# Retuned pacing of the background adaLN modulation work across the attention-output, w_out and FFN-up phases

A Trainium2 kernel in Tile, reviewed for correctness before it was run.

## The reference

~~~python
import math
import jax, jax.numpy as jnp
from jax import lax
import numpy as np
D_MODEL = 2048
BATCH = 1
SEQ = 256
DEPTH = 1
CONV_CH = 1024
CONV_KERNEL = 31
N_HEADS = 8
HEAD_DIM = 128
ATTN_WIDTH = N_HEADS * HEAD_DIM
ROT_DIM = HEAD_DIM // 4
ROPE_THETA = 500000.0
MOBA_BLOCK = 256
MOBA_TOPK = 3
Q_CHUNK = 64
N_BRANCH = 2
D_FF = 5632
FFN_CONV = 3
LN_EPS = 1e-5
DEEPNORM_ALPHA = (2.0 * DEPTH) ** 0.25
DEEPNORM_BETA = (8.0 * DEPTH) ** -0.25
IN_SPLITS = [2 * CONV_CH,
             2 * CONV_CH + ATTN_WIDTH,
             2 * CONV_CH + 2 * ATTN_WIDTH,
             2 * CONV_CH + 3 * ATTN_WIDTH]
IN_COLS = 2 * CONV_CH + 3 * ATTN_WIDTH + N_BRANCH * D_MODEL
kernel_name = "hybrid_conformer_moba_convffn_deepnorm_adaln"
def layer_norm(x, g, b):
    xf = x.astype(jnp.float32)
    mu = xf.mean(-1, keepdims=True)
    var = jnp.square(xf - mu).mean(-1, keepdims=True)
    return ((xf - mu) * lax.rsqrt(var + LN_EPS)).astype(x.dtype) * g + b
def causal_depthwise_conv(x, w, b):
    k = w.shape[0]
    xp = jnp.pad(x, ((0, 0), (k - 1, 0), (0, 0)))
    y = lax.conv_general_dilated(xp, w[:, None, :].astype(x.dtype), window_strides=(1,), padding="VALID",
                                 dimension_numbers=("NWC", "WIO", "NWC"),
                                 feature_group_count=x.shape[-1])
    return y + b
def rope_tables(seq_len, dtype):
    pos = jnp.arange(seq_len, dtype=jnp.float32)
    inv_freq = ROPE_THETA ** (-jnp.arange(0, ROT_DIM, 2, dtype=jnp.float32) / ROT_DIM)
    ang = pos[:, None] * inv_freq[None, :]
    return jnp.cos(ang).astype(dtype), jnp.sin(ang).astype(dtype)
def apply_partial_rope(x, cos, sin):
    half = ROT_DIM // 2
    x1, x2, rest = x[..., :half], x[..., half:ROT_DIM], x[..., ROT_DIM:]
    c = cos[None, :, None, :]
    s = sin[None, :, None, :]
    return jnp.concatenate([x1 * c - x2 * s, x1 * s + x2 * c, rest], axis=-1)
def moba_attention(q, k, v):
    b, h, s, dh = q.shape
    sp = -(-s // MOBA_BLOCK) * MOBA_BLOCK
    pad = ((0, 0), (0, 0), (0, sp - s), (0, 0))
    q, k, v = jnp.pad(q, pad), jnp.pad(k, pad), jnp.pad(v, pad)
    nb = sp // MOBA_BLOCK
    ks = min(MOBA_TOPK, nb)
    kb = k.reshape(b, h, nb, MOBA_BLOCK, dh)
    vb = v.reshape(b, h, nb, MOBA_BLOCK, dh)
    k_mean = kb.astype(jnp.float32).mean(axis=3)
    gate = jnp.einsum("bhsd,bhnd->bhsn", q.astype(jnp.float32), k_mean)
    q_block = jnp.arange(sp) // MOBA_BLOCK
    fully_past = jnp.arange(nb)[None, :] < q_block[:, None]
    gate = jnp.where(fully_past, gate, -jnp.inf)
    _, sel = lax.top_k(gate, ks)
    n_chunks = sp // Q_CHUNK
    q_c = q.reshape(b, h, n_chunks, Q_CHUNK, dh).transpose(2, 0, 1, 3, 4)
    sel_c = sel.reshape(b, h, n_chunks, Q_CHUNK, ks).transpose(2, 0, 1, 3, 4)
    gather_blocks = jax.vmap(jax.vmap(lambda blocks, idx: blocks[idx]))
    scale = HEAD_DIM ** -0.5
    def chunk_attend(args):
        ci, qc, selc = args
        q_start = ci * Q_CHUNK
        blk = q_start // MOBA_BLOCK
        q_pos = q_start + jnp.arange(Q_CHUNK)
        k_sel = gather_blocks(kb, selc)
        v_sel = gather_blocks(vb, selc)
        k_own = lax.dynamic_index_in_dim(kb, blk, axis=2, keepdims=False)
        v_own = lax.dynamic_index_in_dim(vb, blk, axis=2, keepdims=False)
        s_sel = jnp.einsum("bhqd,bhqntd->bhqnt", qc, k_sel,
                           preferred_element_type=jnp.float32).reshape(b, h, Q_CHUNK, ks * MOBA_BLOCK) * scale
        s_own = jnp.einsum("bhqd,bhtd->bhqt", qc, k_own, preferred_element_type=jnp.float32) * scale
        sel_ok = jnp.repeat(jnp.arange(ks) < blk, MOBA_BLOCK)
        own_ok = (blk * MOBA_BLOCK + jnp.arange(MOBA_BLOCK))[None, :] <= q_pos[:, None]
        logits = jnp.concatenate([jnp.where(sel_ok, s_sel, -jnp.inf),
                                  jnp.where(own_ok, s_own, -jnp.inf)], axis=-1)
        p = jax.nn.softmax(logits, axis=-1).astype(v.dtype)
        p_sel = p[..., :ks * MOBA_BLOCK].reshape(b, h, Q_CHUNK, ks, MOBA_BLOCK)
        p_own = p[..., ks * MOBA_BLOCK:]
        return (jnp.einsum("bhqnt,bhqntd->bhqd", p_sel, v_sel)
                + jnp.einsum("bhqt,bhtd->bhqd", p_own, v_own))
    out = lax.map(chunk_attend, (jnp.arange(n_chunks), q_c, sel_c))
    out = out.transpose(1, 2, 0, 3, 4).reshape(b, h, sp, dh)
    return out[:, :, :s]
def token_mixer(u, cos, sin, w_in, conv_dw_w, conv_dw_b, conv_ln_g, conv_ln_b,
                w_conv_out, b_conv_out, w_attn_out, w_out):
    b, s, _ = u.shape
    proj = u @ w_in
    glu_in, q, k, v, gate_logits = jnp.split(proj, IN_SPLITS, axis=-1)
    a_lin, a_gate = jnp.split(glu_in, 2, axis=-1)
    hc = a_lin * jax.nn.sigmoid(a_gate)
    hc = causal_depthwise_conv(hc, conv_dw_w, conv_dw_b)
    hc = jax.nn.silu(layer_norm(hc, conv_ln_g, conv_ln_b))
    y_conv = hc @ w_conv_out + b_conv_out
    q = apply_partial_rope(q.reshape(b, s, N_HEADS, HEAD_DIM), cos, sin).transpose(0, 2, 1, 3)
    k = apply_partial_rope(k.reshape(b, s, N_HEADS, HEAD_DIM), cos, sin).transpose(0, 2, 1, 3)
    v = v.reshape(b, s, N_HEADS, HEAD_DIM).transpose(0, 2, 1, 3)
    o = moba_attention(q, k, v).transpose(0, 2, 1, 3).reshape(b, s, ATTN_WIDTH)
    y_attn = o @ w_attn_out
    g_conv, g_attn = jnp.split(jax.nn.sigmoid(gate_logits), N_BRANCH, axis=-1)
    return (g_conv * y_conv + g_attn * y_attn) @ w_out
def conv_ffn(u, w_up, ffn_dw_w, ffn_dw_b, w_down):
    hid = u @ w_up
    a, val = jnp.split(hid, 2, axis=-1)
    a = causal_depthwise_conv(a, ffn_dw_w, ffn_dw_b)
    return (jax.nn.silu(a) * val) @ w_down
def setup_inputs(seed: int = 0) -> dict:
    key = jax.random.key(seed)
    ks = jax.random.split(key, 24)
    f32 = jnp.float32
    L = DEPTH
    def nrm(k, shape, scale):
        return jax.random.normal(k, shape, f32) * scale
    return {
        "x": nrm(ks[0], (BATCH, SEQ, D_MODEL), 1.0),
        "c": nrm(ks[1], (BATCH, D_MODEL), 1.0),
        "w_ada": nrm(ks[2], (L, D_MODEL, 6 * D_MODEL), 0.1 * D_MODEL ** -0.5),
        "b_ada": nrm(ks[3], (L, 6 * D_MODEL), 0.02),
        "w_in": nrm(ks[4], (L, D_MODEL, IN_COLS), D_MODEL ** -0.5),
        "conv_dw_w": nrm(ks[5], (L, CONV_KERNEL, CONV_CH), CONV_KERNEL ** -0.5),
        "conv_dw_b": nrm(ks[6], (L, CONV_CH), 0.02),
        "conv_ln_g": 1.0 + nrm(ks[7], (L, CONV_CH), 0.02),
        "conv_ln_b": nrm(ks[8], (L, CONV_CH), 0.02),
        "w_conv_out": nrm(ks[9], (L, CONV_CH, D_MODEL), CONV_CH ** -0.5),
        "b_conv_out": nrm(ks[10], (L, D_MODEL), 0.02),
        "w_attn_out": nrm(ks[11], (L, ATTN_WIDTH, D_MODEL), ATTN_WIDTH ** -0.5),
        "w_out": nrm(ks[12], (L, D_MODEL, D_MODEL), D_MODEL ** -0.5 * DEEPNORM_BETA),
        "ln1_g": 1.0 + nrm(ks[13], (L, D_MODEL), 0.02),
        "ln1_b": nrm(ks[14], (L, D_MODEL), 0.02),
        "w_up": nrm(ks[15], (L, D_MODEL, 2 * D_FF), D_MODEL ** -0.5),
        "ffn_dw_w": nrm(ks[16], (L, FFN_CONV, D_FF), FFN_CONV ** -0.5),
        "ffn_dw_b": nrm(ks[17], (L, D_FF), 0.02),
        "w_down": nrm(ks[18], (L, D_FF, D_MODEL), D_FF ** -0.5 * DEEPNORM_BETA),
        "ln2_g": 1.0 + nrm(ks[19], (L, D_MODEL), 0.02),
        "ln2_b": nrm(ks[20], (L, D_MODEL), 0.02),
    }
def reference(x, c, w_ada, b_ada, w_in, conv_dw_w, conv_dw_b, conv_ln_g, conv_ln_b,
              w_conv_out, b_conv_out, w_attn_out, w_out, ln1_g, ln1_b,
              w_up, ffn_dw_w, ffn_dw_b, w_down, ln2_g, ln2_b):
    cos, sin = rope_tables(x.shape[1], x.dtype)
    c_act = jax.nn.silu(c)
    for l in range(DEPTH):
        mod = c_act @ w_ada[l] + b_ada[l]
        shift1, scale1, gate1, shift2, scale2, gate2 = jnp.split(mod[:, None, :], 6, axis=-1)
        u = x * (1 + scale1) + shift1
        y = token_mixer(u, cos, sin, w_in[l], conv_dw_w[l], conv_dw_b[l], conv_ln_g[l], conv_ln_b[l],
                        w_conv_out[l], b_conv_out[l], w_attn_out[l], w_out[l])
        x = layer_norm(DEEPNORM_ALPHA * x + (1 + gate1) * y, ln1_g[l], ln1_b[l])
        u = x * (1 + scale2) + shift2
        y = conv_ffn(u, w_up[l], ffn_dw_w[l], ffn_dw_b[l], w_down[l])
        x = layer_norm(DEEPNORM_ALPHA * x + (1 + gate2) * y, ln2_g[l], ln2_b[l])
    return x
_first_inputs = setup_inputs
def setup_inputs(seed=0):
    import zlib
    import numpy as np
    out = dict(_first_inputs(seed))
    spreads = {}
    factors = {'b_ada': 3.487,
     'conv_dw_b': 7.624,
     'conv_ln_g': 8.0,
     'conv_ln_b': 8.0,
     'b_conv_out': 8.0,
     'ffn_dw_b': 8.0,
     'ln2_g': 2.915,
     'ln2_b': 2.87}
    for name, (base, spread) in spreads.items():
        noise = np.random.default_rng([zlib.crc32(name.encode()), seed]).standard_normal(out[name].shape)
        drawn = base * np.exp(spread * noise) if base else spread * noise
        out[name] = __import__('jax').numpy.asarray(drawn.astype(out[name].dtype))
    for name, factor in factors.items():
        out[name] = (out[name] * factor).astype(out[name].dtype)
    return out
_narrow_inputs = setup_inputs
def setup_inputs(seed=0):
    out = dict(_narrow_inputs(seed))
    wider = {'conv_ln_g': 3.68, 'conv_ln_b': 3.77, 'ln2_g': 3.27, 'ln2_b': 3.28}
    for name, times in wider.items():
        mean = out[name].mean()
        out[name] = (mean + times * (out[name] - mean)).astype(out[name].dtype)
    return out
_drawn_inputs = setup_inputs
def setup_inputs(seed=0):
    import zlib
    import numpy as np
    out = dict(_drawn_inputs(seed))
    spreads = {}
    factors = {}
    for name, (base, spread) in spreads.items():
        noise = np.random.default_rng([zlib.crc32(name.encode()), seed]).standard_normal(out[name].shape)
        drawn = base * np.exp(spread * noise) if base else spread * noise
        out[name] = __import__('jax').numpy.asarray(drawn.astype(out[name].dtype))
    for name, factor in factors.items():
        out[name] = (out[name] * factor).astype(out[name].dtype)
    return out
~~~

## The kernel before

This version passed the check below.

~~~python
from collections import deque
from contextlib import ExitStack
import concourse.bass as bass
import concourse.tile as tile
from concourse import mybir
from concourse._compat import with_exitstack
F32 = mybir.dt.float32
F32R = mybir.dt.float32r
AF = mybir.ActivationFunctionType
OP = mybir.AluOpType
AX = mybir.AxisListType
PSUM = bass.MemoryType.PSUM
D = 2048
S = 256
KT = D // 128
CC = 1024
CT = CC // 128
CK = 31
H = 8
HD = 128
ROT = 32
FF = 5632
FT = FF // 128
EPS = 1e-5
ALPHA = 2.0 ** 0.25
QSCALE = HD ** -0.5
NEG = -1e30
@with_exitstack
def layer_kernel(ctx: ExitStack, tc: tile.TileContext, x, c, w_ada, b_ada, w_in, conv_dw_w, conv_dw_b,
                 conv_ln_g, conv_ln_b, w_conv_out, b_conv_out, w_attn_out, w_out, ln1_g, ln1_b,
                 w_up, ffn_dw_w, ffn_dw_b, w_down, ln2_g, ln2_b, k_ident, k_mask, k_rope, out):
    nc = tc.nc
    x = x[0]
    w_ada, b_ada, w_in, w_conv_out, w_attn_out, w_out, w_up, w_down = (
        t[0] for t in (w_ada, b_ada, w_in, w_conv_out, w_attn_out, w_out, w_up, w_down))
    conv_dw_w, ffn_dw_w = conv_dw_w[0], ffn_dw_w[0]
    ln2_g, ln2_b = ln2_g[0], ln2_b[0]
    cst = ctx.enter_context(tc.tile_pool(name="cst", bufs=1))
    big = ctx.enter_context(tc.tile_pool(name="big", bufs=1))
    st = ctx.enter_context(tc.tile_pool(name="st", bufs=5))
    wk = ctx.enter_context(tc.tile_pool(name="wk", bufs=2))
    ps = ctx.enter_context(tc.tile_pool(name="ps", bufs=2, space=PSUM))
    def pst(name, tag="m"):
        return ps.tile([128, 512], F32, tag=tag, name=name, bufs=6 if tag == "a" else 2)
    def slot(i, shape, dt, name):
        return big.tile(shape, dt, tag=f"h{i}", name=name)
    def traced():
        return nc.cur_bb.bb.instructions
    def order(a, b):
        tc.add_manual_dep(b, a.name, mybir.DependencyInfo(mybir.DependencyClass.NoSync, mybir.DependencyReason.DATA),
                          reason="issue order")
    lazy = set()
    def idle(op):
        lazy.add(op.ins.name)
    def keep_order(start, engines=(mybir.EngineType.DVE, mybir.EngineType.Activation)):
        last = {}
        for ins in list(traced())[start:]:
            if ins.engine in engines:
                if ins.engine in last:
                    order(last[ins.engine], ins)
                last[ins.engine] = ins
        return last
    def wide(i, dt, name):
        return [slot(i + j, [128, 8, 256], dt, f"{name}{j}") for j in range(2)]
    ident = cst.tile([128, 128], F32, name="ident")
    rows = slot(13, [128, 6, 128], F32, "rows")
    nc.scalar.dma_start(rows[0:16, 0], c.rearrange("o (r p) -> (o r) p", p=128))
    nc.scalar.dma_start(ident, k_ident)
    nc.scalar.dma_start(rows[0:96, 1], b_ada.rearrange("(r p) -> r p", p=128))
    xr = [slot(i, [128, D], F32, f"xr{i}") for i in (11, 16)]
    def load_x(a, b):
        prev = [i for i in traced() if i.engine == mybir.EngineType.SP][-1]
        for t in range(2):
            op = nc.sync.dma_start(xr[t][:, a * 128:b * 128], x[t * 128:(t + 1) * 128, a * 128:b * 128])
            order(prev, op.ins)
    def columns(name, i, n):
        p = pst(name + "_ps")
        nc.tensor.transpose(p[:, :n], rows[:n, i], ident[:n, :n])
        t = cst.tile([128, n], F32, name=name)
        return t, p[:, :n]
    def vec(ap):
        return ap.rearrange("o (r p) -> (o r) p", p=128)
    ccol, p = columns("ccol", 0, 16)
    nc.scalar.activation(ccol, p, AF.Silu)
    bada, p = columns("bada", 1, 96)
    nc.scalar.copy(bada, p)
    ones = cst.tile([128, 128], F32, name="ones")
    nc.gpsimd.memset(ones, 1.0)
    mask = cst.tile([128, 256], F32, name="mask")
    ropec = cst.tile([128, 256], F32, name="ropec")
    ropes = cst.tile([128, 256], F32, name="ropes")
    rows2 = wk.tile([44, 128], F32, name="rows2", bufs=1)
    def load_vectors():
        prev = [i for i in traced() if i.engine == mybir.EngineType.SP][-1]
        def put(dst, src):
            nc.gpsimd.dma_start(dst, src)
        r0 = 0
        for ap, n in ((conv_dw_b, 8), (conv_ln_g, 8), (conv_ln_b, 8), (b_conv_out, 16), (ln1_g, 16), (ln1_b, 16),
                      (ffn_dw_b, 44)):
            put(rows[r0:r0 + n, 2], vec(ap))
            r0 += n
        cwr = conv_dw_w.rearrange("k (r p) -> (k r) p", p=128)
        fwr = ffn_dw_w.rearrange("k (r p) -> (k r) p", p=128)
        put(rows[:, 3], cwr[:128])
        put(rows[:120, 4], cwr[128:])
        put(rows[:88, 5], fwr[:88])
        put(rows2, fwr[88:])
        put(mask, k_mask)
        put(ropec, k_rope[0])
        put(ropes, k_rope[1])
    xT = wide(0, F32, "xT")
    def turn_x(a, b, late=False):
        for k in range(a, b, 2):
            p = pst("px", "m")
            for j in range(2):
                for t in range(2):
                    op = nc.tensor.transpose(p[:, j * 256 + t * 128:j * 256 + t * 128 + 128],
                                             xr[t][:, (k + j) * 128:(k + j + 1) * 128], ident)
                    if late:
                        idle(op)
            nc.scalar.copy(xT[k // 8][:, k % 8:k % 8 + 2], p.rearrange("p (a b) -> p a b", a=2))
    def cwcol(k, t):
        i = k * CT + t
        return cw[i // 128][:, i % 128:i % 128 + 1]
    def fwcol(k, t):
        i = k * FT + t
        return fw[i // 88][:, i % 88:i % 88 + 1]
    mod = cst.tile([128, 96], F32, name="mod")
    ada_done = [0]
    pieces, spare, EA = [0], [0], 1
    LZ = 99
    later = []
    quiet = [False]
    cap = [9]
    def ada(cols, done, n=None):
        n = n or 1024 // len(cols)
        piece = pieces[0]
        pieces[0] += 1
        w = n * len(cols)
        m = 1024 // w
        acc_all = wk.tile([128, 1024], F32, tag="acc", name="acc", bufs=2)
        acc = acc_all[:, :w]
        row = cols[0] >= 5 * D
        if row:
            nc.gpsimd.memset(acc, 0.0)
            nc.gpsimd.dma_start(acc[0:1], b_ada[cols[0]:cols[0] + n].rearrange("(o n) -> o n", o=1))
        for k0 in range(0, KT, m):
            if piece < EA:
                raw = slot((8, 9, 10, 12, 14, 15)[spare[0] % 6], [128, 1024], F32, "araw")
                spare[0] += 1
            else:
                raw = st.tile([128, 1024], F32, tag="raw", name="araw")
            for j in range(m):
                src = w_ada[(k0 + j) * 128:(k0 + j + 1) * 128]
                if len(cols) == 2:
                    src = src[:, cols[0]:cols[0] + 4096].rearrange("p (a b) -> p a b", a=2)[:, :, :n]
                    nc.sync.dma_start(raw[:, j * w:(j + 1) * w].rearrange("p (a b) -> p a b", a=2), src)
                else:
                    nc.sync.dma_start(raw[:, j * w:(j + 1) * w], src[:, cols[0]:cols[0] + n])
            for j in range(m):
                k = k0 + j
                r = raw[:, j * w:(j + 1) * w]
                if not cols[0]:
                    h = acc_all[:, (k % 2) * 512:(k % 2) * 512 + 512]
                    if k < 2:
                        nc.vector.tensor_scalar(h, r, ccol[:, k:k + 1], None, OP.mult)
                    else:
                        nc.vector.scalar_tensor_tensor(h, r, ccol[:, k:k + 1], h, OP.mult, OP.add)
                    if k == KT - 1:
                        nc.vector.tensor_tensor(acc, acc, h, OP.add)
                elif k == 0 and not row:
                    nc.scalar.activation(acc, r, AF.Copy, scale=ccol[:, 0:1])
                else:
                    op = nc.vector.scalar_tensor_tensor(acc, r, ccol[:, k:k + 1], acc, OP.mult, OP.add)
                    if ada_done[0] >= LZ:
                        idle(op)
            yield 1.15 if k0 else 0.1
        later.append([3, lambda: done(acc, cols, n)])
        ada_done[0] += 1
        yield 0.3
    def to_columns(acc, cols, n, quick=False):
        w = n * len(cols)
        red = wk.tile([128, 8], F32, tag="red", name="red")
        junk = wk.tile([128, 128], F32, tag="junk", name="junk", bufs=1)
        for b in range(w // 512):
            p = pst("pa")
            for i in range(4):
                j = b * 4 + i
                nc.tensor.transpose(p[:, i * 128:(i + 1) * 128], acc[:, j * 128:(j + 1) * 128], ident)
            if quick:
                nc.vector.tensor_reduce(red[:, b * 4:b * 4 + 4], p.rearrange("p (a b) -> p a b", a=4), AX.X, OP.add)
            else:
                for i in range(4):
                    j = b * 4 + i
                    nc.scalar.activation(junk, p[:, i * 128:(i + 1) * 128], AF.Copy, accum_out=red[:, j:j + 1])
        m = n // 128
        for i, c0 in enumerate(cols):
            a = c0 // 128
            if (a // 16) % 3 == 0:
                nc.vector.tensor_tensor(mod[:, a:a + m], red[:, i * m:(i + 1) * m], bada[:, a:a + m], OP.add)
            else:
                nc.vector.scalar_tensor_tensor(mod[:, a:a + m], red[:, i * m:(i + 1) * m], 1.0, bada[:, a:a + m],
                                               OP.add, OP.add)
    uh, ul = wide(2, F32R, "uh"), wide(4, F32R, "ul")
    def split(hi, lo, src, tmp=None):
        nc.scalar.copy(hi, src)
        nc.vector.tensor_tensor(lo, src, hi.bitcast(F32), OP.subtract)
    def make_u(acc, cols, n):
        start = len(traced())
        to_columns(acc, cols, n, True)
        if not cols[0]:
            ready.append(chunk(in_src(0)[:128], 1024, True))
        for k in range(cols[0] // 128, cols[0] // 128 + n // 128):
            h, j = divmod(k, 8)
            t = wk.tile([128, 256], F32, tag="t", bufs=4, name="u")
            sc, sh = mod[:, 16 + k:17 + k], mod[:, k:k + 1]
            nc.scalar.activation(t, xT[h][:, j], AF.Identity, bias=sh, scale=sc)
            split(uh[h][:, j], ul[h][:, j], t)
        if not cols[0]:
            for ins in keep_order(start).values():
                head.enter_context(tc.issue_after(ins))
    ready, head = [], ExitStack()
    gate2 = []
    ada_q = deque()
    bg_q = deque()
    att_q = deque()
    for i in range(2):
        ada_q.append(ada([i * 256, D + i * 256], make_u, 256))
    for i in range(1, 4):
        ada_q.append(ada([i * 512, D + i * 512], make_u))
    g1 = cst.tile([128, 16], F32, name="g1")
    def make_g1(acc, cols, n):
        to_columns(acc, cols, n)
        a = cols[0] // 128
        nc.vector.tensor_scalar(g1[:, a - 32:a - 24], mod[:, a:a + 8], 1.0 / ALPHA, None, OP.mult)
    for i in range(2):
        ada_q.append(ada([2 * D + i * 1024], make_g1))
    u2h, u2l, after_ln1 = [], [], []
    def make_u2(acc, cols, n):
        to_columns(acc, cols, n)
        k0 = (cols[0] - 3 * D) // 128
        u2_cols(k0)
        after_ln1.append(k0)
        if normed[0] > k0:
            u2_tiles(k0, min(4, normed[0] - k0))
    x1 = []
    def x1_tokens():
        x1.extend(slot((8, 10)[t], [128, D], F32, f"x1_{t}") for t in range(2))
        for k in range(0, KT, 2):
            for j in range(2):
                h, i = divmod(k + j, 8)
                idle(nc.scalar.activation(xT[h][:, i], xT[h][:, i], AF.Identity, bias=l1b[:, k + j:k + j + 1],
                                     scale=l1g[:, k + j:k + j + 1]))
            yield 0.3
        yield 1.0
        for k in range(0, KT, 2):
            p = pst("px1")
            for t in range(2):
                for j in range(2):
                    nc.tensor.transpose(p[:, t * 256 + j * 128:t * 256 + j * 128 + 128],
                                        xT[(k + j) // 8][:, (k + j) % 8, t * 128:(t + 1) * 128], ident)
            for t in range(2):
                nc.scalar.copy(x1[t][:, k * 128:k * 128 + 256], p[:, t * 256:t * 256 + 256])
            yield 0.5
    normed = [0]
    us = cst.tile([128, 16], F32, name="us")
    ub = cst.tile([128, 16], F32, name="ub")
    def u2_cols(k0):
        ks = slice(k0, k0 + 4)
        t2, s2 = mod[:, 48 + k0:52 + k0], mod[:, 64 + k0:68 + k0]
        nc.vector.tensor_tensor(us[:, ks], l1g[:, ks], s2, OP.mult)
        nc.vector.tensor_tensor(ub[:, ks], l1b[:, ks], s2, OP.mult)
        nc.vector.tensor_tensor(ub[:, ks], ub[:, ks], t2, OP.add)
    def u2_tiles(k0, n=4):
        for k in range(k0, k0 + n):
            h, j = divmod(k, 8)
            t = wk.tile([128, 256], F32, tag="t", bufs=4, name="u2")
            if k < 2:
                nc.scalar.activation(u2h[h][:, j], xT[h][:, j], AF.Identity, bias=ub[:, k:k + 1], scale=us[:, k:k + 1])
                nc.scalar.activation(t, xT[h][:, j], AF.Identity, bias=ub[:, k:k + 1], scale=us[:, k:k + 1])
                nc.vector.tensor_tensor(u2l[h][:, j], t, u2h[h][:, j].bitcast(F32), OP.subtract)
                continue
            nc.scalar.activation(t, xT[h][:, j], AF.Identity, bias=ub[:, k:k + 1], scale=us[:, k:k + 1])
            split(u2h[h][:, j], u2l[h][:, j], t)
        if k0 + n == KT:
            bg_q.append(x1_tokens())
    for i in range(4):
        ada_q.append(ada([3 * D + i * 512, 4 * D + i * 512], make_u2))
    for i in range(2):
        ada_q.append(ada([5 * D + i * 1024], lambda acc, cols, n: gate2.append(acc)))
    def drain(q):
        while q:
            for _ in q[0]:
                pass
            q.popleft()
    def ada_until(n):
        while ada_done[0] < n:
            if next(ada_q[0], None) is None:
                ada_q.popleft()
        finish(ada_done[0] - n)
    def finish(keep=0):
        while len(later) > keep:
            later.pop(0)[1]()
    def tick():
        for e in later:
            e[0] -= 1
        while later and later[0][0] <= 0:
            later.pop(0)[1]()
    class Rate:
        def __init__(self):
            self.left = 0.0
        def step(self, q, amount):
            self.left += amount
            while q and self.left > 0:
                r = next(q[0], None)
                if r is None:
                    q.popleft()
                else:
                    self.left -= r
            if not q:
                self.left = 0.0
    rates = {"ada": 0.0, "bg": 0.0, "att": 0.7}
    r_ada, r_bg, r_att = Rate(), Rate(), Rate()
    def chunk(src, width, two=False):
        n = src.shape[0] // 128
        raw = st.tile([128, 1024], F32, tag="raw", name="wraw")[:, :n * width]
        if n > 1:
            nc.sync.dma_start(raw.rearrange("p (j c) -> p j c", j=n), src.rearrange("(j p) c -> p j c", j=n))
        elif two:
            nc.sync.dma_start(raw.rearrange("p (a b) -> p a b", a=2), src)
        else:
            nc.sync.dma_start(raw, src)
        if not quiet[0]:
            tick()
        wh = st.tile([128, 1024], F32R, tag="wh", name="wh", bufs=3)[:, :n * width]
        wl = st.tile([128, 1024], F32R, tag="wl", name="wl", bufs=3)[:, :n * width]
        nc.scalar.copy(wh, raw)
        nc.vector.tensor_tensor(wl, raw, wh.bitcast(F32), OP.subtract)
        if ada_done[0] < cap[0] and not quiet[0]:
            r_ada.step(ada_q, rates["ada"])
        r_att.step(att_q, rates["att"])
        r_bg.step(bg_q, rates["bg"])
        return wh, wl
    def feat(banks, part, wh, wl, ah, al, first, last):
        for i in range(len(banks) * part, len(banks) * (part + 1)):
            o = banks[i // 2][:, (i % 2) * 256:(i % 2) * 256 + 256]
            cs = slice(i * 128, (i + 1) * 128)
            nc.tensor.matmul(o, wh[:, cs], ah, start=first and i % 2 == 0, stop=False, skip_group_check=True)
            nc.tensor.matmul(o, wh[:, cs], al, start=False, stop=False, skip_group_check=True)
            nc.tensor.matmul(o, wl[:, cs], ah, start=False, stop=last, skip_group_check=True)
    def toks(banks, part, wh, wl, ah, al, first, last):
        ts = slice(part * 128, (part + 1) * 128)
        m, width = len(banks) // 2, wh.shape[1]
        for n in range(m):
            cs = slice(n * 512, min((n + 1) * 512, width))
            o = banks[part * m + n][:, :cs.stop - cs.start]
            nc.tensor.matmul(o, ah[:, ts], wh[:, cs], start=first, stop=False)
            nc.tensor.matmul(o, al[:, ts], wh[:, cs], start=False, stop=False)
            nc.tensor.matmul(o, ah[:, ts], wl[:, cs], start=False, stop=last)
    def group(rows, src, ah, al, fn, two=False, tags="aaaa", need=None, ready=(), hold=0, width=None):
        banks = [pst(f"acc{i}{t}", t) for i, t in enumerate(tags)]
        held, width = [], width or 256 * len(tags)
        ready, n = list(ready), 1024 // width
        for k in range(rows[0], rows[-1] + 1, n):
            for j in range(k, k + n):
                if need:
                    need(j)
            w = ready.pop(0) if ready else chunk(src[k * 128:(k + n) * 128], width, two)
            for j in range(n):
                cs = slice(j * width, (j + 1) * width)
                held.append((w[0][:, cs], w[1][:, cs], ah(k + j), al(k + j), k + j == rows[0],
                             k + j == rows[-1]))
            if k == rows[0] and len(rows) > 1 or rows[-1] - hold < k + n - 1 < rows[-1]:
                continue
            start = len(traced())
            for part in range(2):
                for h in held:
                    fn(banks, part, *h)
            if hold and k + n > rows[-1]:
                keep_order(start, (mybir.EngineType.PE,))
            held = []
        return banks
    lin = slot(6, [128, 8, 256], F32, "lin")
    gat = slot(7, [128, 8, 256], F32, "gat")
    qk = [slot(8, [128, 8, 256], F32, "q"), slot(9, [128, 8, 256], F32, "k")]
    v = slot(10, [128, 2, 1024], F32, "v")
    hcs = []
    gates = [None, None]
    def flat(t):
        return t.rearrange("p a b -> p (a b)")
    def in_src(g):
        if g < 2:
            return w_in[:, :2 * CC].rearrange("k (a b) -> k a b", a=2)[:, :, g * 512:(g + 1) * 512]
        return w_in[:, g * 1024:(g + 1) * 1024]
    def store(g):
        if g < 2:
            return [flat(lin)[:, g * 1024:g * 1024 + 512], flat(lin)[:, g * 1024 + 512:g * 1024 + 1024],
                    flat(gat)[:, g * 1024:g * 1024 + 512], flat(gat)[:, g * 1024 + 512:g * 1024 + 1024]]
        if g < 4:
            return [flat(qk[g - 2])[:, i * 512:(i + 1) * 512] for i in range(4)]
        if g == 4:
            return [flat(v)[:, i * 512:(i + 1) * 512] for i in range(4)]
        i, j = divmod(g - 5, 2)
        if gates[i] is None:
            gates[i] = wide((14, 12)[i], F32, f"g{'ab'[i]}")
        return [flat(gates[i][j])[:, b * 512:(b + 1) * 512] for b in range(4)]
    def uk(t):
        return lambda k: t[k // 8][:, k % 8]
    seen = set()
    def in_item(g, k0, k1):
        banks = group(list(range(k0, k1)), in_src(g), uk(uh), uk(ul), toks if g == 4 else feat, two=g < 2,
                      need=lambda k: ada_until(1 if k < 2 else k // 4 + 2), ready=ready)
        dst = store(g)
        last = k1 == KT
        with tc.high_priority():
            for i in range(4):
                if g in seen:
                    nc.vector.tensor_tensor(dst[i], banks[i], dst[i], OP.add)
                else:
                    nc.scalar.copy(dst[i], banks[i])
        if last and g >= 5:
            for i in range(4):
                nc.scalar.activation(dst[i], dst[i], AF.Sigmoid)
        seen.add(g)
        if last:
            if g < 2:
                if not hcs:
                    hcs.append(slot(11, [128, 8, 286], F32, "hc"))
                    nc.vector.memset(hcs[0][:, :, 0:30], 0.0)
                hc = hcs[0]
                a = slice(g * 4, g * 4 + 4)
                nc.scalar.activation(gat[:, a], gat[:, a], AF.Sigmoid)
                nc.vector.tensor_tensor(hc[:, a, 30:286], lin[:, a], gat[:, a], OP.mult)
                bg_q.append(conv(g))
                if g == 1:
                    bg_q.append(conv_norm())
            elif g < 4:
                att_q.append(rope(g - 2))
            elif g == 4:
                att_q.append(attention())
    cacc, chi = [None], []
    pr = wk.tile([128, 2, 2, 256], F32, name="pr", bufs=1)
    def conv(g):
        hc = hcs[0]
        if g == 0:
            cacc[0] = slot(16, [128, 8, 256], F32, "cacc")
        for c0 in (g * 4, g * 4 + 2):
            o = cacc[0][:, c0:c0 + 2]
            for k in range(CK):
                if c0 == 6 and k == CK - 10:
                    quiet[0] = True
                if k == 0:
                    for i in range(2):
                        nc.scalar.activation(o[:, i], hc[:, c0 + i, 0:256], AF.Identity, bias=cb[:, c0 + i:c0 + i + 1],
                                             scale=cwcol(0, c0 + i))
                    continue
                for i in range(2):
                    src, w = hc[:, c0 + i, k:k + 256], cwcol(k, c0 + i)
                    if k % 6 == 0:
                        nc.vector.scalar_tensor_tensor(o[:, i], src, w, o[:, i], OP.mult, OP.add)
                    else:
                        nc.scalar.activation(pr[:, k % 2, i], src, AF.Copy, scale=w)
                if k % 6:
                    nc.vector.tensor_tensor(o, o, pr[:, k % 2], OP.add)
                yield 0.65
    def conv_norm():
        a = cacc[0]
        pm = pst("pm")
        for t in range(CT):
            nc.tensor.matmul(pm[:, :256], ones, a[:, t], start=t == 0, stop=t == CT - 1)
        mean, rstd = pr[:, 0, 0], pr[:, 0, 1]
        nc.scalar.activation(mean, pm[:, :256], AF.Copy, scale=1.0 / CC)
        yield 0.8
        pv = pst("pv")
        sq = slot(7, [128, 8, 256], F32, "sq")
        CN = 4
        for t in range(0, CT, CN):
            ts = slice(t, t + CN)
            nc.vector.tensor_tensor(a[:, ts], a[:, ts], mean[:, None, :].to_broadcast([128, CN, 256]), OP.subtract)
            nc.scalar.activation(sq[:, ts], a[:, ts], AF.Square)
            for j in range(t, t + CN):
                nc.tensor.matmul(pv[:, :256], ones, sq[:, j], start=j == 0, stop=j == CT - 1)
        nc.scalar.activation(mean[:, 0:1], sq[:, 7, 0:1], AF.Sqrt)
        yield 2.7
        nc.vector.tensor_scalar(rstd, pv[:, :256], 1.0 / CC, EPS, OP.mult, OP.add)
        nc.scalar.activation(rstd, rstd, AF.Sqrt)
        yield 0.8
        nc.vector.reciprocal(rstd, rstd)
        yield 2.5
        chi.append(slot(7, [128, 8, 256], F32R, "chi"))
        chi.append(slot(8, [128, 8, 256], F32R, "clo"))
        for t, n in ((0, 1), (1, 1), (2, 2), (4, 2), (6, 2)):
            ts = slice(t, t + n)
            nc.vector.tensor_tensor(a[:, ts], a[:, ts], rstd[:, None, :].to_broadcast([128, n, 256]), OP.mult)
            for j in range(t, t + n):
                nc.scalar.activation(a[:, j], a[:, j], AF.Silu, bias=clb[:, j:j + 1], scale=clg[:, j:j + 1])
            split(chi[0][:, ts], chi[1][:, ts], a[:, ts])
        yield 5.6
        quiet[0] = False
    rps = []
    def rope(i):
        t = qk[i]
        if not rps:
            rps.append(slot(6, [128, 2, 2, 2, 256], F32, "rp"))
        rp = rps[0][:, i]
        for j in range(4):
            a = j * 32
            nc.gpsimd.dma_start(rp[a:a + 32, 0], t[0:32, 2 * j:2 * j + 2])
            nc.gpsimd.dma_start(rp[a:a + 16, 1], t[16:32, 2 * j:2 * j + 2])
            nc.gpsimd.dma_start(rp[a + 16:a + 32, 1], t[0:16, 2 * j:2 * j + 2])
        yield 0.1
        nc.vector.tensor_tensor(rp[:, 0], rp[:, 0], ropec[:, None, :].to_broadcast([128, 2, 256]), OP.mult)
        nc.vector.tensor_tensor(rp[:, 1], rp[:, 1], ropes[:, None, :].to_broadcast([128, 2, 256]), OP.mult)
        nc.vector.tensor_tensor(rp[:, 0], rp[:, 0], rp[:, 1], OP.add)
        for j in range(4):
            nc.gpsimd.dma_start(t[0:32, 2 * j:2 * j + 2], rp[j * 32:j * 32 + 32, 0])
        yield 1.8
    oh = []
    def attention():
        q, k = qk
        pp = slot(7, [128, 5, 384], F32, "pp")
        oh.append(slot(6, [128, 8, 256], F32R, "ohi"))
        def head(h):
            s01 = pst("s01")
            s0, s1 = s01[:, 0:128], s01[:, 128:384]
            nc.tensor.matmul(s0, q[:, h, 0:128], k[:, h, 0:128], start=True, stop=True)
            nc.tensor.matmul(s1, q[:, h, 128:256], k[:, h], start=True, stop=True)
            p = pp[:, h % 2]
            nc.vector.tensor_tensor(p[:, 0:128], s0, mask[:, 128:256], OP.add)
            nc.vector.tensor_tensor(p[:, 128:384], s1, mask, OP.add)
            mx = wk.tile([128, 6], F32, tag="mx", name="mx")
            nc.vector.tensor_reduce(mx[:, 0:1], p[:, 0:128], AX.X, OP.max)
            nc.vector.tensor_reduce(mx[:, 1:2], p[:, 128:384], AX.X, OP.max)
            nc.vector.tensor_scalar(mx[:, 2:4], mx[:, 0:2], -QSCALE, None, OP.mult)
            rg = (p[:, 0:128], p[:, 128:384])
            for i in range(2):
                nc.scalar.activation(rg[i], rg[i], AF.Exp, bias=mx[:, 2 + i:3 + i], scale=QSCALE,
                                     accum_out=mx[:, 4 + i:5 + i])
            nc.vector.reciprocal(mx[:, 4:6], mx[:, 4:6])
            for i in range(2):
                nc.scalar.activation(rg[i], rg[i], AF.Copy, scale=mx[:, 4 + i:5 + i])
        def turn(h):
            tp = pst("tp")
            for a in range(3):
                nc.tensor.transpose(tp[:, a * 128:(a + 1) * 128], pp[:, h % 2, a * 128:(a + 1) * 128], ident)
            nc.scalar.copy(pp[:, 2 + h % 3], tp[:, :384])
        def tail(h):
            pt = pp[:, 2 + h % 3]
            o = pst("po")
            hs = slice(h * 128, (h + 1) * 128)
            nc.tensor.matmul(o[:, :256], v[:, 0, hs], pt[:, 0:256], start=True, stop=False, skip_group_check=True)
            nc.tensor.matmul(o[:, 128:256], v[:, 1, hs], pt[:, 256:384], start=False, stop=True,
                             skip_group_check=True)
            split(oh[0][:, h], q[:, h], o[:, :256])
        for h in range(H + 2):
            if h < H:
                head(h)
                yield 1.2
            if 0 < h <= H:
                turn(h - 1)
                yield 0.2
            if h > 1:
                tail(h - 2)
                yield 0.2
        oh.append(slot(9, [128, 8, 256], F32R, "olo"))
        for i in range(4):
            cs = slice(i * 512, (i + 1) * 512)
            nc.vector.tensor_copy(flat(oh[1])[:, cs], flat(q)[:, cs])
    ra0 = 1.0
    G0 = 4
    ra, rb = 0.35, 1.5
    items = [(g, 0, 2, 1.0, 0.0) for g in range(G0)] + [(g, 2, 4, ra0, 0.0) for g in range(G0)]
    items += [(g, 0, 4, ra0, 0.0) for g in range(G0, 9)]
    items += [(0, 4, 8, ra0, 0.0), (1, 4, 8, ra0, 0.0), (2, 4, 12, ra0, 0.0), (3, 4, 12, ra0, 0.0),
              (0, 8, KT, ra0, 0.0), (1, 8, KT, ra, rb), (2, 12, KT, ra, rb), (3, 12, KT, ra, rb)]
    items += [(g, 4, KT, ra, rb) for g in range(4, 9)]
    for _ in range(8):
        next(ada_q[0])
    load_x(0, 4)
    turn_x(0, 4)
    ada_until(1)
    plan = {}
    for i, n in enumerate((5, 4, 6)):
        plan.setdefault(n, []).append(lambda i=i: load_x(4 * i + 4, 4 * i + 8))
    plan.setdefault(6, []).append(load_vectors)
    for i, n in enumerate((8, 11, 12)):
        plan.setdefault(n, []).append(lambda i=i: turn_x(4 * i + 4, 4 * i + 8, True))
    for i, (g, k0, k1, ra, rb) in enumerate(items):
        rates["ada"], rates["bg"] = ra, rb
        in_item(g, k0, k1)
        head.close()
        ready.clear()
        for f in plan.get(i, ()):
            f()
        if i == 12:
            vecs, p = columns("vecs", 2, 116)
            nc.scalar.copy(vecs, p)
            cb, clg, clb, bco, l1g, l1b, fb = (vecs[:, a:b] for a, b in
                                               ((0, 8), (8, 16), (16, 24), (24, 40), (40, 56), (56, 72), (72, 116)))
            cw = []
            for i, n in ((3, 128), (4, 120)):
                t, p = columns(f"cw{i}", i, n)
                nc.scalar.copy(t, p)
                cw.append(t)
            fw0, p = columns("fw0", 5, 88)
            nc.scalar.copy(fw0, p)
            p = pst("fw1_ps")
            nc.tensor.transpose(p[:, :44], rows2, ident[:44, :44])
            fw1 = cst.tile([128, 44], F32, name="fw1")
            nc.scalar.copy(fw1, p[:, :44])
            fw = [fw0, fw1]
    drain(att_q)
    rates["ada"] = 0.1
    ga, gb = gates
    for g in range(2):
        banks = group(list(range(8)), w_attn_out[:, g * 1024:(g + 1) * 1024], lambda k: oh[0][:, k],
                      lambda k: oh[1][:, k], feat)
        for i in range(4):
            b = flat(gb[g])[:, i * 512:(i + 1) * 512]
            nc.vector.tensor_tensor(b, banks[i], b, OP.mult)
    rates["ada"] = 0.5
    mh, ml = wide(2, F32R, "mh"), wide(4, F32R, "ml")
    for g in range(2):
        src = w_conv_out[:, g * 1024:(g + 1) * 1024]
        banks = group(list(range(8)), src, lambda k: chi[0][:, k], lambda k: chi[1][:, k], feat)
        for i in range(4):
            cs = slice(i * 512, (i + 1) * 512)
            a, b = flat(ga[g])[:, cs], flat(gb[g])[:, cs]
            for j in range(2):
                t = 2 * i + j
                nc.vector.scalar_tensor_tensor(ga[g][:, t], banks[i][:, j * 256:j * 256 + 256],
                                               bco[:, g * 8 + t:g * 8 + t + 1], ga[g][:, t], OP.add, OP.mult)
            nc.vector.tensor_tensor(a, a, b, OP.add)
            split(flat(mh[g])[:, cs], flat(ml[g])[:, cs], a)
    ln1 = slot(9, [128, 4, 256], F32, "ln1")
    m0, la, lb, lc = (ln1[:, i] for i in range(4))
    def stats(t):
        d = xT[t // 8][:, t % 8]
        sq = wk.tile([128, 256], F32, tag="t", bufs=4, name="sq1")
        nc.scalar.activation(sq, d, AF.Square)
        nc.tensor.matmul(stat[0], ones, d, start=t == 0, stop=t == KT - 1, skip_group_check=True)
        nc.tensor.matmul(stat[1], ones, sq, start=False, stop=t == KT - 1, skip_group_check=True)
        return sq
    def ln1_tiles():
        for t in range(8):
            nc.vector.tensor_tensor(xT[0][:, t], xT[0][:, t], m0, OP.subtract)
            stats(t)
            yield 0.34
    up_src = w_up.rearrange("k (a b) -> k a b", a=2)
    NB = 9
    rates["bg"] = 0.5
    rates["ada"] = 0.9
    cuts = (0, 8, 12, 16)
    for t0, t1 in zip(cuts, cuts[1:]):
        nt = t1 - t0
        if t1 == 16:
            rates["ada"] = 0.6
        banks = group(list(range(KT)), w_out[:, t0 * 128:t1 * 128], uk(mh), uk(ml), feat, tags="a" * (nt // 2),
                      hold=4 if t1 == 16 else 0)
        if t1 == 16:
            rates["ada"] = 0.0
            for k in range(3):
                src = up_src[k * 128:(k + 1) * 128, :, 0:512]
                ready.append(chunk(src, 1024, True))
            zone = len(traced())
        for i in range(nt):
            t = t0 + i
            d = xT[t // 8][:, t % 8]
            nc.vector.scalar_tensor_tensor(d, banks[i // 2][:, (i % 2) * 256:(i % 2) * 256 + 256], g1[:, t:t + 1], d,
                                           OP.mult, OP.add)
        if t0 == 0:
            pm = pst("pm0")
            for t in range(2):
                nc.tensor.matmul(pm[:, :256], ones, xT[0][:, t], start=t == 0, stop=t == 1)
            nc.scalar.activation(m0, pm[:, :256], AF.Copy, scale=1.0 / 256)
            for h in range(2):
                nc.vector.tensor_tensor(xT[1][:, h * 4:h * 4 + 4], xT[1][:, h * 4:h * 4 + 4],
                                        m0[:, None, :].to_broadcast([128, 4, 256]), OP.subtract)
            pms = pst("pms")
            stat = [pms[:, :256], pms[:, 256:]]
            bg_q.append(ln1_tiles())
        else:
            for t in range(t0, t1):
                sq = stats(t)
        if t0 == 8:
            nc.scalar.activation(lc[:, 0:1], sq[:, 0:1], AF.Sqrt)
            ada_until(NB)
            drain(bg_q)
    def norm(k, n, center):
        o = xT[k // 8][:, k % 8:k % 8 + n]
        op = nc.vector.tensor_tensor(o, o, (lc if center else la)[:, None, :].to_broadcast([128, n, 256]),
                                     OP.subtract if center else OP.mult)
        if k >= 2:
            idle(op)
    def norm_rest():
        for k in range(2, KT):
            norm(k, 1, True)
            norm(k, 1, False)
            if k // 4 * 4 in after_ln1:
                u2_tiles(k, 1)
            normed[0] = k + 1
            yield 1.0
    def normed_until(k):
        while normed[0] <= k:
            next(rest)
    nc.scalar.activation(lb, stat[0], AF.Square, scale=1.0 / D)
    nc.vector.tensor_scalar(la, stat[1], 1.0 / D, EPS / ALPHA ** 2, OP.mult, OP.add)
    nc.scalar.activation(lc, stat[0], AF.Copy, scale=1.0 / D)
    nc.vector.tensor_tensor(la, la, lb, OP.subtract)
    nc.scalar.activation(la, la, AF.Sqrt)
    norm(0, 2, True)
    nc.vector.reciprocal(la, la)
    norm(0, 1, False)
    norm(1, 1, False)
    u2h += wide(14, F32R, "u2h")
    u2l += wide(12, F32R, "u2l")
    u2_tiles(0, 2)
    last = keep_order(zone)
    normed[0] = 2
    after = ExitStack()
    for ins in last.values():
        after.enter_context(tc.issue_after(ins))
    rest = norm_rest()
    bg_q.append(rest)
    NP = 7
    free = [2, 3, 4, 5, 6, 7, 9, 11, 16]
    pslots, hslots = free[:NP], free[NP:] + free[:NP] + [0, 1]
    part, hid = {}, []
    hist = []
    def up_need(k):
        normed_until(k)
        ada_until(max(NB, k // 4 + 8))
    def up_item(g, k0, k1):
        src = up_src[:, :, g * 512:(g + 1) * 512]
        banks = group(list(range(k0, k1)), src, uk(u2h), uk(u2l), feat, two=True, tags=("aaaa", "aamm")[len(hist) % 2],
                      need=up_need, ready=() if hist else ready)
        hist.append(g)
        fresh = g not in part
        if k1 < KT or not fresh:
            if fresh:
                part[g] = slot(pslots[g], [128, 8, 256], F32, "part")
            p = part[g]
            for i in range(4):
                pc = flat(p)[:, i * 512:(i + 1) * 512]
                if fresh:
                    nc.scalar.copy(pc, banks[i])
                else:
                    nc.vector.tensor_tensor(pc, banks[i], pc, OP.add)
        if k1 < KT:
            return
        hid.append(slot(hslots[g], [128, 8, 256], F32R, "hid"))
        for i in range(4):
            f = g * 4 + i
            a, val = (banks[j // 2][:, (j % 2) * 256:(j % 2) * 256 + 256] if fresh else p[:, j] for j in (i, i + 4))
            t = wk.tile([128, 256], F32, tag="t", bufs=4, name="ffa")
            nc.scalar.activation(t, a, AF.Identity, bias=fb[:, f:f + 1], scale=fwcol(2, f))
            nc.vector.scalar_tensor_tensor(t[:, 1:256], a[:, 0:255], fwcol(1, f), t[:, 1:256], OP.mult, OP.add)
            nc.vector.scalar_tensor_tensor(t[:, 2:256], a[:, 0:254], fwcol(0, f), t[:, 2:256], OP.mult, OP.add)
            nc.scalar.activation(t, t, AF.Silu)
            nc.vector.tensor_tensor(t, t, val, OP.mult)
            split(hid[g][:, i], hid[g][:, 4 + i], t)
    cap[0] = 99
    rates["bg"] = 0.5
    fitems = [(g, 0, 8) for g in range(NP)]
    fitems += [(g, 8 if g < NP else 0, KT) for g in range(FT // 4)]
    for i, it in enumerate(fitems):
        rates["ada"] = 0.9 if ada_done[0] < 11 else 0.35 if i < 2 * NP else 0.35
        up_item(*it)
        after.close()
        rates["bg"] = 0.3
    drain(bg_q)
    lrows = [slot(i, [128, D], F32, n) for i, n in ((14, "l2g"), (15, "l2b"))]
    for r, src in zip(lrows, (ln2_g, ln2_b)):
        nc.gpsimd.dma_start(r, bass.AP(tensor=src.tensor, offset=src.offset, ap=[[0, 128], [1, D]]))
    l2g, l2b = lrows
    g2row = slot(12, [128, D], F32, "g2row")
    inv = cst.tile([128, 1], F32, name="inv")
    nc.vector.memset(inv, 1.0 / ALPHA)
    def gate_row(k):
        if k != FT - 8:
            return
        drain(ada_q)
        finish()
        for i in range(4):
            p = pst("pg")
            nc.tensor.matmul(p, ones, gate2[i // 2][:, (i % 2) * 512:(i % 2) * 512 + 512], start=True, stop=True)
            nc.scalar.activation(g2row[:, i * 512:i * 512 + 512], p, AF.Identity, bias=inv, scale=1.0 / ALPHA)
    def finish_rows(t):
        mv = cst.tile([128, nc.vector.BN_AGGR_DIM], F32, name=f"mv{t}")
        nc.vector.bn_aggr(mv, bst[t])
        rs = cst.tile([128, 1], F32, name=f"rs{t}")
        nc.vector.tensor_scalar(rs, mv[:, 1:2], EPS / ALPHA ** 2, None, OP.add)
        nc.scalar.activation(rs, rs, AF.Sqrt)
        start = len(traced())
        edge = (0, 1024, 2048) if t == 0 else (0, 1152, 1728, 2048)
        for cs in map(slice, edge, edge[1:]):
            nc.vector.scalar_tensor_tensor(x1[t][:, cs], x1[t][:, cs], mv[:, 0:1], l2g[:, cs], OP.subtract, OP.mult)
            if t == 0 and cs.start == 0:
                continue
            if cs.stop == edge[1 if t else 2]:
                nc.vector.reciprocal(rs, rs)
            for ds in (cs,) if t else map(slice, edge, edge[1:]):
                nc.vector.scalar_tensor_tensor(x1[t][:, ds], x1[t][:, ds], rs, l2b[:, ds], OP.mult, OP.add)
                nc.sync.dma_start(out[0, t * 128:(t + 1) * 128, ds], x1[t][:, ds])
        if t:
            keep_order(start, (mybir.EngineType.DVE,))
    C2 = 1792
    rates["ada"] = 0.35
    nst = [0, 0]
    bst = [cst.tile([128, 4 if C2 == 1536 else 5, nc.vector.BN_STATS_DIM], F32, name=f"bst{t}") for t in range(2)]
    for g, (c0, c1) in enumerate(((0, 1024), (1024, C2), (C2, 2048))):
        banks = group(list(range(FT)), w_down[:, c0:c1], lambda k: hid[k // 4][:, k % 4],
                      lambda k: hid[k // 4][:, 4 + k % 4], toks, tags=("aaaa", "mm" if C2 == 1536 else "mmaa", "aa")[g], width=c1 - c0,
                      hold=12 if g == 2 else 0,
                      need=None if g else gate_row)
        if g == 0:
            yt = slot(13, [128, 4, 512], F32, "yt")
        m = len(banks) // 2
        for t in range(2):
            for n in range(m):
                cs = slice(c0 + n * 512, min(c0 + (n + 1) * 512, c1))
                y = yt[:, 2 * t + n, :cs.stop - cs.start]
                nc.vector.tensor_tensor(y, banks[m * t + n][:, :cs.stop - cs.start], g2row[:, cs], OP.mult)
                nc.vector.tensor_tensor(x1[t][:, cs], x1[t][:, cs], y, OP.add)
                nc.vector.bn_stats(bst[t][:, nst[t]], x1[t][:, cs])
                nst[t] += 1
            if g == 2:
                finish_rows(t)
    for engine, w in ((mybir.EngineType.DVE, 8), (mybir.EngineType.Activation, 2),
                      (mybir.EngineType.PE, 1)):
        seq = [i for i in traced() if i.engine == engine]
        for n, i in enumerate(seq):
            if w and n >= w and i.name in lazy:
                order(seq[n - w], i)
_INS = ['x', 'c', 'w_ada', 'b_ada', 'w_in', 'conv_dw_w', 'conv_dw_b', 'conv_ln_g', 'conv_ln_b',
        'w_conv_out', 'b_conv_out', 'w_attn_out', 'w_out', 'ln1_g', 'ln1_b',
        'w_up', 'ffn_dw_w', 'ffn_dw_b', 'w_down', 'ln2_g', 'ln2_b']
_OUTS = [((1, 256, 2048), 'float32')]
def _constants():
    import numpy as np
    pos = np.arange(S, dtype=np.float32)
    inv = np.float32(500000.0) ** (-np.arange(0, ROT, 2, dtype=np.float32) / np.float32(ROT))
    ang = (pos[:, None] * inv[None, :].astype(np.float32)).astype(np.float32)
    cos, sin = np.cos(ang).T, np.sin(ang).T
    rope = np.stack([np.concatenate([cos, cos] * 4), np.concatenate([-sin, sin] * 4)]).astype(np.float32)
    mask = np.zeros((128, 256), np.float32)
    mask[:, 128:] = np.where(np.arange(128)[None, :] <= np.arange(128)[:, None], 0.0, NEG)
    return {"k_ident": np.eye(128, dtype=np.float32), "k_mask": mask, "k_rope": rope}
def kernel(**inputs):
    import numpy as _np
    import concourse.bacc as _bacc
    import concourse.tile as _tile
    from concourse import mybir as _mybir
    from concourse.bass_utils import run_bass_kernel_spmd as _run
    nc = _bacc.Bacc("TRN2", target_bir_lowering=False, num_devices=1)
    consts = _constants()
    arrays, args = {}, []
    for name in _INS + list(consts):
        a = _np.ascontiguousarray(inputs[name] if name in inputs else consts[name])
        arrays[f"in_{name}_dram"] = a
        args.append(nc.dram_tensor(f"in_{name}_dram", a.shape, _mybir.dt.from_np(a.dtype), kind="ExternalInput").ap())
    for i, (shape, dtype) in enumerate(_OUTS):
        dt = _mybir.dt.from_np(_np.dtype(dtype))
        args.append(nc.dram_tensor(f"out_{i}_dram", shape, dt, kind="ExternalOutput").ap())
    with _tile.TileContext(nc, schedule_with_timeline_sim=True) as tc:
        layer_kernel(tc, *args)
    r = _run(nc, [arrays], core_ids=[0])
    return r.results[0]["out_0_dram"]
~~~

## The change

The adaLN modulation products run as background generators, advanced by a fractional budget each time a weight chunk is loaded. This version spreads that work more evenly. It advances faster during the attention output projection (0.1 to 0.35), and slower during w_out (0.9 to 0.75) and the first part of the FFN up projection (0.9 to 0.72). The arithmetic is unchanged; only the places where the modulation steps are issued among the matmul chunks move.

~~~diff
--- before.py
+++ after.py
@@ -609,9 +609,9 @@
             fw1 = cst.tile([128, 44], F32, name="fw1")
             nc.scalar.copy(fw1, p[:, :44])
             fw = [fw0, fw1]
     drain(att_q)
-    rates["ada"] = 0.1
+    rates["ada"] = 0.35
     ga, gb = gates
     for g in range(2):
         banks = group(list(range(8)), w_attn_out[:, g * 1024:(g + 1) * 1024], lambda k: oh[0][:, k],
                       lambda k: oh[1][:, k], feat)
@@ -648,9 +648,9 @@
             yield 0.34
     up_src = w_up.rearrange("k (a b) -> k a b", a=2)
     NB = 9
     rates["bg"] = 0.5
-    rates["ada"] = 0.9
+    rates["ada"] = 0.75
     cuts = (0, 8, 12, 16)
     for t0, t1 in zip(cuts, cuts[1:]):
         nt = t1 - t0
         if t1 == 16:
@@ -763,9 +763,9 @@
     rates["bg"] = 0.5
     fitems = [(g, 0, 8) for g in range(NP)]
     fitems += [(g, 8 if g < NP else 0, KT) for g in range(FT // 4)]
     for i, it in enumerate(fitems):
-        rates["ada"] = 0.9 if ada_done[0] < 11 else 0.35 if i < 2 * NP else 0.35
+        rates["ada"] = 0.72 if ada_done[0] < 11 else 0.35
         up_item(*it)
         after.close()
         rates["bg"] = 0.3
     drain(bg_q)
~~~

## The check

The check is the build for the chip, then a run in the instruction-level simulator with its race detector on. The run must end, and the outputs must be finite and agree with the reference within bounds. The ways it can end:

A. it passes
B. a data race: two accesses to the same memory (SBUF, PSUM or DRAM) that nothing orders, a PSUM bank conflict among them
C. a semaphore race: a wait that different increments can meet, or an increment or clear that is not ordered with a wait and can change what the wait sees
D. deadlock or hang: instructions wait on each other for ever, whether the build finds the cycle, the simulator stops, or the run times out
E. NaN or inf turns up in an output or on the way
F. wrong values: finite, but they differ from the reference by more than the check allows
G. a read of memory that was never written or still holds another tile's data, or an access out of bounds
H. the build refuses the kernel: no space, an operand or instruction that the hardware rules do not allow, or a check of the builder such as low-precision accumulation
I. the chip stops the program with an error

## The review, before the run

Only `rates["ada"]` changes, so the risk is program order: a modulation column read before it is written, or a slot requested while its holder waits on the requester.

**Cost model.** A 1024-wide piece costs 0.1 + 15·1.15 = 17.35 before its completion step, then 0.3. Its `done` runs three `tick()`s later.

**`g1` before use.** Nothing forces piece 7 before `g1[:, t:t + 1]` is read; pace alone does.
- The items loop is unchanged. It ends with `ada_done` = 6 and piece 7 about 11 units in.
- `quiet` is off by then. The convolution and its norm cost about 90 units, and items 18–25 supply 76·1.5 = 114.
- The attention groups add 16·0.35 = 5.6, and w_conv_out adds 8. Piece 7 therefore ends early in w_conv_out.
- Against the old schedule the budget is +4.0 after attention, +1.6 after the first w_out group and +0.4 after the second. It never falls behind. Safe.

**u2 pieces 8 and 9.** `ada_until(NB)` forces both and `finish` runs their callbacks before `u2_tiles(0, 2)`. `normed[0] > k0` keeps `make_u2` away from the empty `u2h` list. `cap` = 9 stops further pieces. Safe.

**PSUM tag "m" during w_out.** `pms` holds one of two slots for the statistics. `to_columns` needs one slot at a time, and its readers follow at once. Safe.

**Least trusted place: piece 11 against FFN-up item 7.** Odd items use tags `"aamm"` and hold both "m" slots until evacuation. Item 7 is `(0, 8, 16)` and needs u2 tiles 12–15. Suppose `make_u2` for k0 = 12 were traced after item 7's first "m" matmul. Its `pa` would wait for banks whose remaining matmuls wait for `pa`, which is a deadlock. `need(12)` calling `ada_until(11)` would land exactly there. The lower rate moves toward this edge, so it must be counted.
- Item 0 takes three chunks from `ready` and loads 5. Items 1–6 load 8 each, so there are 53 chunks before item 7.
- Pieces 10 and 11 need 17.65 + 17.35 = 35.0 before `ada_done` becomes 11. The carried `left` lies in (−1.15, 0].
- At 0.72 that is chunk 49 to 51, still in item 6 at the 0.72 rate. The callback then runs at chunk 52 to 54.
- Chunk 54 is k = 8 of item 7. `group` holds its first chunk, so matmuls begin only after chunk 55. Slots are given at first write, so `pa` comes first even in the worst case.
- `need(8)` calls `ada_until(10)`, which keeps the pending entry and does not disturb this.

The margin is one chunk, but it holds.

**Piece 10 (k0 = 8).** Its callback falls at about chunk 28–29, in item 3, an `"aamm"` item. Its `pa` waits for that item's evacuation, but item 3 needs only k < 8. The old pace landed in the same item. Safe.

**Two `acc` slots.** Callbacks lag three chunks, while a full piece at these rates takes over 20. Gate piece 12 starts long after piece 10's accumulator is released, and piece 13 after piece 11's. Both gate pieces are finished by about chunk 147 of 176, and `gate_row` drains them otherwise. Safe.

**x1 tokens.** They start near chunk 54, after every u2 read of `xT` is traced, and end near chunk 80. `hid` takes slots 0 and 1 only at chunks 160 and 176. `px1` tiles inside an `"aamm"` item only wait. Safe.

**Slot 9 (`ln1`).** `norm_rest` is paced by `bg`, which is unchanged, and ends before `part[6]`. Safe.

**Ordering edges.** `order`, `keep_order` and `issue_after` all point forward in trace order. No lazy edge makes item 3's or item 7's matmuls wait on blocked work.

**Races and numerics.** Tile generates the semaphores from the new order. Sums keep their operand order. Shapes and dtypes are untouched.

Chances: A 91%, B 1%, C 1%, D 4%, E 0.5%, F 0.5%, G 1%, H 0.5%, I 0.5%.

Forecast: A

## The result

The version passed the check.

## An earlier try

An earlier version of this change deadlocked:

~~~text
DeadlockException: Deadlock detected!
Tile l2g_14151 (needed by I-14153, InstDMACopy from kernel.py::774) is waiting for a slot of tag 'h14' of pool 'big' (bufs=1); all of that tag's slots are held by u2h0_7971.
Tile acc_11851 (needed by I-11852, InstMemset from kernel.py::145) is waiting for a slot of tag 'acc' (without tag= or offset=, a tile's tag is its name) of pool 'wk' (bufs=2); all of that tag's slots are held by acc_10070, acc_9072.
Tile l2b_14152 (needed by I-14154, InstDMACopy from kernel.py::774) is waiting for a slot of tag 'h15' of pool 'big' (bufs=1); all of that tag's slots are held by u2h1_7972.
Tile pa_10025 (needed by I-10026, InstMatmult from kernel.py::189) is waiting for a slot of tag 'm' of pool 'ps' (bufs=2); all of that tag's slots are held by acc2m_9895, acc3m_9896.
Tile wh_10176 (needed by I-10178, InstTensorCopy from kernel.py::337) is waiting for a slot of tag 'wh' (without tag= or offset=, a tile's tag is its name) of pool 'st' (bufs=3); all of that tag's slots are held by wh_10066, wh_10109, wh_10141.
[cut]
~~~

From that version to this one:

~~~diff
--- before.py
+++ after.py
@@ -764,7 +764,7 @@
     fitems = [(g, 0, 8) for g in range(NP)]
     fitems += [(g, 8 if g < NP else 0, KT) for g in range(FT // 4)]
     for i, it in enumerate(fitems):
-        rates["ada"] = 0.62 if ada_done[0] < 11 else 0.35
+        rates["ada"] = 0.72 if ada_done[0] < 11 else 0.35
         up_item(*it)
         after.close()
         rates["bg"] = 0.3
~~~

## Which parts matter

Each of these was run through the same check:

- the change without its part at lines 613 to 613 (from `rates["ada"] = 0.1`) of the kernel before: passed the check
- the change without its part at lines 652 to 652 (from `rates["ada"] = 0.9`) of the kernel before: passed the check
- the change without its part at lines 767 to 767 (from `rates["ada"] = 0.9 if ada_done[0] < 11 else 0.35 if i < 2 * NP else 0.`) of the kernel before: passed the check

## Why

The edit changes three pacing numbers, so it can only move modulation work, and the work its callbacks start, in code order. Three places are the main ones to check under that.

**1. The last u2 piece against FFN-up item 7.** This place decides.

Odd FFN-up items run with tags `"aamm"` and take both "m" slots. In item 7 the slots come free only at the evacuation `nc.vector.tensor_tensor(pc, banks[i], pc, OP.add)`, after the item's last matmul. Item 7 is `(0, 8, 16)`. Its k = 12–15 matmuls read u2 columns that exist only after `to_columns` has run for the eleventh piece, and `to_columns` needs an "m" slot for `p = pst("pa")`.

The count runs over loaded chunks:
- Item 0 takes three chunks from `ready` and loads five. Items 1–6 load 48, so item 7 begins at chunk 54.
- `ada_until(NB)` leaves `ada_done` at 9. Pieces 10 and 11 cost 17.65 + 17.35 = 35.0, and the carried `left` lies above −1.15 and at most 0.
- At 0.72 the eleventh piece completes at chunk 49–51. `later.append([3, ...])` puts its callback at chunk 52–54.
- `group` holds its first chunk, so item 7's matmuls are traced only after chunk 55. `pa` comes first in code order and takes its slots first.

The earlier try differs only in 0.62. There the piece would complete at chunk 57–59. `need(12)`, just before chunk 58, calls `ada_until(11)` and runs the callback on the spot, whatever the carry.

In code order the holders come first: item 7's `acc2m` and `acc3m`, already written for k = 8–11. The waiter `pa` comes second, and the k = 12–15 matmuls and the evacuation come last. So `pa` waits for the evacuation, which waits for those matmuls, which wait for u2 columns that wait for `pa`.

The log names exactly this pair: `pa_10025` waits, and the slots "are held by acc2m_9895, acc3m_9896". If tile numbers rise with the code, three `wh` tiles held after `pa` and a fourth waiting fit chunks k = 12–15. The l2g and l2b lines follow from it: their slots are held by `u2h0` and `u2h1`, which the stalled matmuls still read.

With line 767 left at 0.9 the callback falls at chunk 42–44, inside item 5. That item is also `"aamm"`, but it reads only k < 8. There `pa` merely waits, and that run passed.

**2. `g1` before its read.** No `ada_until` call before the read of `g1[:, t:t + 1]` for t = 8–11 asks for more than five pieces; only pace brings the seventh piece in time. The new rates give 5.6 + 8 units across the two output projections. The run with line 613 left at 0.1 gave 1.6 + 8 and passed, so the new version has more budget than a version that passed. A lower rate in several of these phases at once could let the read come first (not run).

**3. Pieces 8 and 9 before `u2_tiles(0, 2)`.** `ada_until(NB)` forces both and runs their callbacks, and `cap = [9]` stops further pieces. This also shields FFN-up: the two earlier rates can alter only the fractional carry, which the count above already covers.

Sums keep their operand order, and shapes and dtypes do not change.

**What is not settled.** The exact carry is not shown. By this count a rate from 36.15 / 52, about 0.695, up to 0.9 puts `pa` ahead of item 7's matmuls, and any below 35 / 52, about 0.673, puts it behind them, the order that deadlocked at 0.62. No rate strictly between 0.62 and 0.72 was run. Each part was left out alone and each run passed; pairs were not run.

## On a chip

The pass settles order and values in the simulator. It does not show whether the new pacing is faster on a chip, and nothing shown measures that. The PSUM page of the Trainium skill says the hardware raises an error instead of arbitrating when two engines meet in one bank and quadrant, so a chip run also rests on the generated semaphores.

## The review in hindsight

The review was right. The deciding step was "Least trusted place: piece 11 against FFN-up item 7", worked to "the callback then runs at chunk 52 to 54", with item 7's matmuls only after chunk 55.

It also named the mechanism that the earlier try hit: "`need(12)` calling `ada_until(11)` would land exactly there". The 0.62 try deadlocked on the same pair of tiles, `pa` against `acc2m` and `acc3m`. The reading that items such as 3 make `pa` wait harmlessly agrees with the passing 0.9 run, where the callback falls in item 5.

One small slip: the deadlock count uses loaded chunks, 53 before item 7, while the total in "chunk 147 of 176" and both numbers in "chunks 160 and 176" include the three preloaded ones. Loaded chunks total 173. The difference of three changes no conclusion.

## What to carry to other kernels

When a pacing number decides where background work is traced, treat it as a correctness parameter. Count the trip on which each callback lands, and compare it with the tiles of the same tag that the foreground holds at that trip. A callback that must wait for a slot a loop holds until its end does not close this cycle if the loop can finish without its result, and deadlocks if the loop's later trips read that result. A forced catch-up such as `need(12)` guarantees the data in code order but not a free slot, so count that path too.
